# Start of the blocked triangular inverse in the RWKV-7 chunk path, relative to the pair products that feed it through DRAM

A Trainium2 kernel in Tile, reviewed for correctness before it was run.

## The reference

~~~python
import math
import jax, jax.numpy as jnp
from jax import lax
import numpy as np
D_MODEL = 1024
BATCH = 1
SEQ = 512
DEPTH = 1
HEAD_DIM = 64
RWKV_HEADS = 8
ATTN_HEADS = 8
RWKV_WIDTH = RWKV_HEADS * HEAD_DIM
ATTN_WIDTH = ATTN_HEADS * HEAD_DIM
D_MIX = RWKV_WIDTH + ATTN_WIDTH
DECAY_RANK = 64
ICLR_RANK = 64
MOBA_BLOCK = 256
MOBA_TOPK = 3
Q_CHUNK = 32
RMS_EPS = 1e-6
GN_EPS = 64e-5
NEG = -1e30
N_RWKV_COLS = 3 * RWKV_WIDTH + DECAY_RANK + ICLR_RANK
N_ATTN_COLS = 3 * ATTN_WIDTH
D_IN_PROJ = N_RWKV_COLS + N_ATTN_COLS + D_MIX
RWKV_SPLITS = (RWKV_WIDTH, 2 * RWKV_WIDTH, 3 * RWKV_WIDTH, 3 * RWKV_WIDTH + DECAY_RANK)
kernel_name = "hymba_rwkv7_moba_alibi_sandwich"
def rms_norm(x, g):
    xf = x.astype(jnp.float32)
    y = xf * lax.rsqrt(jnp.mean(xf * xf, axis=-1, keepdims=True) + RMS_EPS)
    return (y * g.astype(jnp.float32)).astype(x.dtype)
def _rwkv7_step(S, inp):
    r_t, w_t, k_t, v_t, a_t, b_t = inp
    Sa = jnp.einsum('bhij,bhj->bhi', S, a_t)
    S = S * w_t[:, :, None, :] + Sa[..., None] * b_t[:, :, None, :] + v_t[..., None] * k_t[:, :, None, :]
    y = jnp.einsum('bhij,bhj->bhi', S, r_t)
    return S, y
def rwkv7_time_mix(p, mu, w0, w2, a0, a2, k_k, k_a, r_k, lnx_w, lnx_b):
    B, T, _ = p.shape
    H, N = RWKV_HEADS, HEAD_DIM
    f32 = jnp.float32
    p_prev = jnp.pad(p, ((0, 0), (1, 0), (0, 0)))[:, :T]
    p = p + (p_prev - p) * mu
    r, k, v, wd, ad = jnp.split(p, RWKV_SPLITS, axis=-1)
    w = -jax.nn.softplus(-(w0 + jnp.tanh(wd) @ w2)) - 0.5
    decay = jnp.exp(-jnp.exp(w.astype(f32)))
    a = jax.nn.sigmoid(a0 + ad @ a2)
    kk = (k * k_k).astype(f32).reshape(B, T, H, N)
    kk = kk / jnp.maximum(jnp.linalg.norm(kk, axis=-1, keepdims=True), 1e-12)
    k = k * (1 + (a - 1) * k_a)
    heads = lambda z: z.astype(f32).reshape(B, T, H, N)
    r_h, k_h, v_h, w_h, a_h = heads(r), heads(k), heads(v), heads(decay), heads(a)
    vec_a = -kk
    vec_b = kk * a_h
    tm = lambda z: jnp.moveaxis(z, 1, 0)
    S0 = jnp.zeros((B, H, N, N), f32)
    _, y = lax.scan(_rwkv7_step, S0, (tm(r_h), tm(w_h), tm(k_h), tm(v_h), tm(vec_a), tm(vec_b)))
    y = jnp.moveaxis(y, 0, 1)
    mean = jnp.mean(y, axis=-1, keepdims=True)
    var = jnp.mean(jnp.square(y - mean), axis=-1, keepdims=True)
    y = (y - mean) * lax.rsqrt(var + GN_EPS)
    y = y.reshape(B, T, H * N) * lnx_w.astype(f32) + lnx_b.astype(f32)
    bonus = jnp.sum(r_h * k_h * r_k.astype(f32), axis=-1, keepdims=True) * v_h
    y = y + bonus.reshape(B, T, H * N)
    return y.astype(p.dtype)
def moba_attention(q, k, v):
    B, T, _ = q.shape
    H, Dh, BS = ATTN_HEADS, HEAD_DIM, MOBA_BLOCK
    f32 = jnp.float32
    nb = -(-T // BS)
    tp = nb * BS
    topk = min(MOBA_TOPK, nb)
    C = Q_CHUNK
    nc = T // C
    q = q.reshape(B, T, H, Dh).transpose(0, 2, 1, 3) * (Dh ** -0.5)
    to_heads = lambda z: jnp.pad(z.reshape(B, T, H, Dh).transpose(0, 2, 1, 3),
                                 ((0, 0), (0, 0), (0, tp - T), (0, 0)))
    kp, vp = to_heads(k), to_heads(v)
    kb = kp.reshape(B, H, nb, BS, Dh)
    vb = vp.reshape(B, H, nb, BS, Dh)
    k_mean = jnp.mean(kb.astype(f32), axis=3)
    t_pos = jnp.arange(T)
    q_blk = t_pos // BS
    gate = jnp.einsum('bhtd,bhnd->bhtn', q.astype(f32), k_mean)
    past = jnp.arange(nb)[None, :] < q_blk[:, None]
    gate = jnp.where(past, gate, NEG)
    _, sel = lax.top_k(gate, topk)
    slopes = 2.0 ** (-8.0 * jnp.arange(1, H + 1, dtype=f32) / H)
    q_c = q.reshape(B, H, nc, C, Dh).transpose(2, 0, 1, 3, 4)
    sel_c = sel.reshape(B, H, nc, C, topk).transpose(2, 0, 1, 3, 4)
    b_ix = jnp.arange(B)[:, None, None, None]
    h_ix = jnp.arange(H)[None, :, None, None]
    def chunk(args):
        qc, sc, ci = args
        t = ci * C + jnp.arange(C)
        ob = (ci * C) // BS
        k_sel = kb[b_ix, h_ix, sc]
        v_sel = vb[b_ix, h_ix, sc]
        s_sel = sc[..., None] * BS + jnp.arange(BS)
        lg_sel = jnp.einsum('bhcd,bhcksd->bhcks', qc, k_sel).astype(f32)
        lg_sel = lg_sel - slopes[None, :, None, None, None] * (t[:, None, None] - s_sel).astype(f32)
        valid = jnp.arange(topk)[None, :] < (t // BS)[:, None]
        lg_sel = jnp.where(valid[:, :, None], lg_sel, NEG)
        k_own = lax.dynamic_slice_in_dim(kp, ob * BS, BS, axis=2)
        v_own = lax.dynamic_slice_in_dim(vp, ob * BS, BS, axis=2)
        s_own = ob * BS + jnp.arange(BS)
        lg_own = jnp.einsum('bhcd,bhsd->bhcs', qc, k_own).astype(f32)
        lg_own = lg_own - slopes[:, None, None] * (t[:, None] - s_own[None, :]).astype(f32)
        lg_own = jnp.where(s_own[None, :] <= t[:, None], lg_own, NEG)
        logits = jnp.concatenate([lg_sel.reshape(B, H, C, topk * BS), lg_own], axis=-1)
        prob = jax.nn.softmax(logits, axis=-1)
        p_sel = prob[..., :topk * BS].reshape(B, H, C, topk, BS).astype(vb.dtype)
        p_own = prob[..., topk * BS:].astype(vb.dtype)
        return (jnp.einsum('bhcks,bhcksd->bhcd', p_sel, v_sel)
                + jnp.einsum('bhcs,bhsd->bhcd', p_own, v_own))
    o = lax.map(chunk, (q_c, sel_c, jnp.arange(nc)))
    return o.transpose(1, 0, 3, 2, 4).reshape(B, T, H * Dh)
def setup_inputs(seed: int = 0) -> dict:
    key = jax.random.key(seed)
    ks = jax.random.split(key, 16)
    L, D = DEPTH, D_MODEL
    nrm = jax.random.normal
    return {
        "x": nrm(ks[0], (BATCH, SEQ, D), jnp.float32),
        "g_pre": 1.0 + 0.05 * nrm(ks[1], (L, D), jnp.float32),
        "w_in": nrm(ks[2], (L, D, D_IN_PROJ), jnp.float32) * D ** -0.5,
        "tshift_mu": jax.random.uniform(ks[3], (L, N_RWKV_COLS), jnp.float32),
        "w0": jax.random.uniform(ks[4], (L, RWKV_WIDTH), jnp.float32, -6.0, 1.0),
        "w2": nrm(ks[5], (L, DECAY_RANK, RWKV_WIDTH), jnp.float32) * 0.5 * DECAY_RANK ** -0.5,
        "a0": 0.1 * nrm(ks[6], (L, RWKV_WIDTH), jnp.float32),
        "a2": nrm(ks[7], (L, ICLR_RANK, RWKV_WIDTH), jnp.float32) * 0.5 * ICLR_RANK ** -0.5,
        "k_k": 0.85 + 0.05 * nrm(ks[8], (L, RWKV_WIDTH), jnp.float32),
        "k_a": 1.0 + 0.05 * nrm(ks[9], (L, RWKV_WIDTH), jnp.float32),
        "r_k": 0.1 * nrm(ks[10], (L, RWKV_HEADS, HEAD_DIM), jnp.float32),
        "lnx_w": 1.0 + 0.05 * nrm(ks[11], (L, RWKV_WIDTH), jnp.float32),
        "lnx_b": 0.02 * nrm(ks[12], (L, RWKV_WIDTH), jnp.float32),
        "w_out": nrm(ks[13], (L, D_MIX, D), jnp.float32) * D_MIX ** -0.5,
        "g_post": 1.0 + 0.05 * nrm(ks[14], (L, D), jnp.float32),
    }
def reference(x, g_pre, w_in, tshift_mu, w0, w2, a0, a2, k_k, k_a, r_k, lnx_w, lnx_b, w_out, g_post):
    for l in range(DEPTH):
        h = rms_norm(x, g_pre[l])
        proj = h @ w_in[l]
        p_rwkv = proj[..., :N_RWKV_COLS]
        p_attn = proj[..., N_RWKV_COLS:N_RWKV_COLS + N_ATTN_COLS]
        gates = proj[..., N_RWKV_COLS + N_ATTN_COLS:]
        y_r = rwkv7_time_mix(p_rwkv, tshift_mu[l], w0[l], w2[l], a0[l], a2[l],
                             k_k[l], k_a[l], r_k[l], lnx_w[l], lnx_b[l])
        q, k, v = jnp.split(p_attn, 3, axis=-1)
        y_a = moba_attention(q, k, v)
        y = jnp.concatenate([y_r, y_a], axis=-1) * jax.nn.silu(gates)
        o = y @ w_out[l]
        x = x + rms_norm(o, g_post[l])
    return x
_drawn_inputs = setup_inputs
def setup_inputs(seed=0):
    import zlib
    import numpy as np
    out = dict(_drawn_inputs(seed))
    spreads = {}
    factors = {'w2': 3.408, 'lnx_b': 4.393}
    for name, (base, spread) in spreads.items():
        noise = np.random.default_rng([zlib.crc32(name.encode()), seed]).standard_normal(out[name].shape)
        drawn = base * np.exp(spread * noise) if base else spread * noise
        out[name] = __import__('jax').numpy.asarray(drawn.astype(out[name].dtype))
    for name, factor in factors.items():
        out[name] = (out[name] * factor).astype(out[name].dtype)
    return out
~~~

## The kernel before

This version produced NaN or inf:

~~~text
NonfiniteError: bd_395 has 16384 nan elements, 100%
~~~

~~~python
import math
from contextlib import ExitStack, nullcontext
import concourse.bass as bass
import concourse.tile as tile
from concourse import mybir
from concourse.masks import make_identity
from concourse._compat import with_exitstack
F32 = mybir.dt.float32
F32R = mybir.dt.float32r
I32 = mybir.dt.int32
AF = mybir.ActivationFunctionType
ALU = mybir.AluOpType
AX = mybir.AxisListType
PSUM = bass.MemoryType.PSUM
DRAM = bass.MemoryType.DRAM
T = 512
D = 1024
HD = 64
C = 64
NCH = T // C
NP = 4
NH = 8
KT = D // 128
NB = T // 128
RMS_EPS = 1e-6
GN_EPS = 64e-5
NEG = -1e30
HALF_DECAY = 0.5 * math.exp(-0.5)
MU, W0, A0, KK, KA, LNW, LNB, RK, GP = 0, 13, 17, 21, 25, 29, 33, 37, 41
NPRM = 49
T_BUFS, AT_BUFS = 7, 3
PS = {"p": 2, "s": 3, "c": 2, "r": 1}
WARM = 9
PLAN = "k1 r1 k2 r2 k3 r3 v1 v2 v3 V q0 c0 G4 G5 q1 c1 G6 G7 q2 c2 G0 G1 q3 c3 G2 G3"
MM = 232.0
@with_exitstack
def hybrid_layer(ctx, tc, x, xt, params, ranks, w_in, w_v, w_out, g_post, out):
    nc = tc.nc
    cst = ctx.enter_context(tc.tile_pool(name="cst", bufs=1))
    big = ctx.enter_context(tc.tile_pool(name="big", bufs=1))
    wp = ctx.enter_context(tc.tile_pool(name="wp", bufs=3))
    tp = ctx.enter_context(tc.tile_pool(name="tp", bufs=1))
    sm = ctx.enter_context(tc.tile_pool(name="sm", bufs=2))
    dr = ctx.enter_context(tc.tile_pool(name="dr", bufs=1, space=DRAM))
    pm = ctx.enter_context(tc.tile_pool(name="pm", bufs=2, space=PSUM))
    taken = {}
    def kept(pool, dims, dt, tag, name, bufs):
        t = pool.tile([128, *dims], dt, tag=tag, name=name, bufs=bufs)
        taken.setdefault((id(pool), tag), []).append(t.tensor.name)
        return t
    def slot(tag, *dims, dt=F32):
        return big.tile([128, *dims], dt, tag=tag, name=f"{tag}_{'r' if dt is F32R else 'f'}")
    def ring(tag, bufs, *dims, dt=F32):
        return kept(tp, dims, dt, tag, tag, bufs)
    def t2(*dims):
        return ring("t", T_BUFS, *(dims or (T,)))
    def at(*dims):
        return ring("at", AT_BUFS, *(dims or (T,)))
    def mps(tag="c"):
        return kept(pm, (512,), F32, tag, "ps_" + tag, PS[tag])
    def small(name, *shape, bufs=2):
        return sm.tile([128, *shape], F32, name=name, tag=name, bufs=bufs)
    def acp(out, in_, scale=1.0):
        nc.scalar.activation(out, in_, AF.Copy, scale=scale)
    def vcp(out, in_):
        nc.vector.tensor_copy(out, in_)
    def flat(m):
        return m.rearrange("p a b -> p (a b)")
    def mm(*args, **kw):
        return tc.keep_in_program_order(nc.tensor.matmul(*args, **kw))
    def tr(out, in_):
        return tc.keep_in_program_order(nc.tensor.transpose(out, in_, ident))
    clock, flows = [0.0], []
    def begin(gen):
        ns, wait = next(gen)
        clock[0] += ns
        flows.append([clock[0] + wait, gen])
    def side(limit):
        n = 0
        for f in list(flows):
            while n < limit and f in flows and f[0] <= clock[0]:
                try:
                    ns, wait = next(f[1])
                except StopIteration:
                    flows.remove(f)
                    break
                clock[0] += ns
                f[0] = clock[0] + wait
                n += ns > 0
    def stream(gen, limit=3):
        for ns in gen:
            clock[0] += ns
            side(limit)
    def drain(done=lambda: not flows):
        while not done():
            clock[0] = max(clock[0], min(f[0] for f in flows))
            side(1)
    def load_w(src):
        raw = wp.tile([128, 512], F32, tag="wraw", name="wraw")
        nc.sync.dma_start(raw, src)
        return raw
    xr = [slot(n, 4, T) for n in ("AR1", "BT1")]
    prm = cst.tile([128, NPRM], F32, name="prm")
    nc.sync.dma_start(prm, params)
    wr = [slot(n, 4, T) for n in ("BT0", "BQ")]
    wh, wl = ([slot(f"Am{i + j}", 4, T, dt=F32R) for j in (0, 2)] for i in range(2))
    def load_v(k):
        raw = wp.tile([128, 512], F32, tag="wraw", name="wraw")
        nc.sync.dma_start(raw.rearrange("p (i c) -> p i c", i=2),
                          w_v[:, k // 2, :, 256 * (k % 2):256 * (k % 2) + 256].rearrange("i p c -> p i c"))
        return raw
    def load_x(k):
        nc.sync.dma_start(xr[k // 4][:, k % 4, :], xt[128 * k:128 * k + 128, :])
    def load_first(j, g, c0=0, c1=512):
        for i, n in enumerate(((12, 4), (0, 8))[j]):
            nc.sync.dma_start(wr[j][:, 2 * g + i, c0:c1], w_in[n, :, 512 * g + c0:512 * g + c1])
    load_x(0)
    load_first(0, 0, 0, 128)
    load_x(1)
    load_first(0, 0, 128, 512)
    load_x(2)
    load_x(3)
    load_first(0, 1)
    for k in range(4, KT):
        load_x(k)
    for g in range(2):
        load_first(1, g)
    keep = cst.tile([128, 2 * NCH, 32], mybir.dt.bfloat16, name="keep")
    nc.vector.memset(keep, 1.0)
    nc.vector.memset(keep[:, :, 0:1], 0.0)
    ps = mps()
    for _ in range(WARM):
        mm(ps, flat(keep[:, 0:4]), flat(keep), start=True, stop=True)
    cols = cst.tile([128, 4], F32, name="cols")
    eps = cols[:, 0:1]
    for i, v in enumerate((RMS_EPS, -HALF_DECAY, 0.5, -0.5)):
        nc.vector.memset(cols[:, i:i + 1], v)
    warm = cst.tile([128, 1], F32, name="warm")
    nc.scalar.activation(warm, eps, AF.Sqrt)
    ident = cst.tile([128, 128], F32, name="ident")
    make_identity(nc, ident)
    ones = cst.tile([128, 1], F32, name="ones")
    nc.vector.memset(ones, 1.0)
    bones = t2(128)
    nc.vector.memset(bones, 0.0)
    nc.vector.memset(bones[0:64, 0:64], 1.0)
    nc.vector.memset(bones[64:128, 64:128], 1.0)
    bones_r = cst.tile([128, 128], F32R, name="bones_r")
    nc.vector.tensor_copy(bones_r, bones)
    ends = cst.tile([128, 2], F32, name="ends")
    nc.vector.tensor_copy(ends, bones[:, 0:128:64])
    mask = cst.tile([128, 2, C], mybir.dt.bfloat16, name="mask")
    nc.vector.memset(mask, 1.0)
    for g in range(2):
        for i, op in enumerate((ALU.is_gt, ALU.is_ge)):
            blk = mask[64 * g:64 * g + 64, i, :]
            nc.gpsimd.affine_select(out=blk, in_=blk, pattern=[[1, C]], compare_op=op,
                                    fill=0.0, base=0, channel_multiplier=-1)
    dist = cst.tile([128, 10, 128], mybir.dt.bfloat16, name="dist")
    alibi = cst.tile([128, NH, NB], F32, name="alibi")
    tri = cst.tile([128, 2, 128], mybir.dt.bfloat16, name="tri")
    def attn_constants():
        for b in range(NB):
            o = b * (b + 1) // 2
            nc.gpsimd.iota(dist[:, o:o + b + 1, :], pattern=[[128, b + 1], [1, 128]], base=-256,
                           channel_multiplier=0, allow_small_or_imprecise_dtypes=True)
            nc.gpsimd.affine_select(out=dist[:, o + b, :], in_=dist[:, o + b, :], pattern=[[-1, 128]],
                                    compare_op=ALU.is_ge, fill=256.0 * NEG, base=0, channel_multiplier=1)
        nc.gpsimd.iota(alibi[:, 0, :], pattern=[[128, NB]], base=-256, channel_multiplier=1,
                       allow_small_or_imprecise_dtypes=True)
        for h in range(NH - 1, -1, -1):
            nc.vector.tensor_scalar(alibi[:, h, :], alibi[:, 0, :], 2.0 ** -(h + 1), None, ALU.mult)
        nc.vector.tensor_copy(tri[:, 0, :], ident)
        nc.gpsimd.memset(tri[:, 1, :], NEG)
        nc.gpsimd.affine_select(out=tri[:, 1, :], in_=tri[:, 1, :], pattern=[[-1, 128]], compare_op=ALU.is_gt,
                                fill=0.0, base=0, channel_multiplier=1)
    attn_constants()
    def col(i):
        return prm[:, i:i + 1]
    def halves(raw, eng):
        hi = wp.tile([128, 512], F32R, tag="whi", name="whi")
        lo = wp.tile([128, 512], F32R, tag="wlo", name="wlo")
        acp(hi, raw)
        eng.tensor_sub(lo, raw, hi.bitcast(F32))
        return hi, lo
    parts, todo = {}, []
    def weights(n):
        for m in range(n, min(n + 3, len(todo))):
            if m not in parts:
                src, eng = todo[m]
                parts[m] = halves(load_v(src[1]) if isinstance(src, tuple) else load_w(src), eng)
        return parts[n]
    def product(ps, ws, g, q):
        w, h = ((ws[0], xhi), (ws[1], xhi), (ws[0], xlo))[q]
        for k in range(4):
            mm(ps, w[:, k * 128:(k + 1) * 128], h[4 * g + k], start=(g + q + k == 0), stop=(g == 1 and q == 2 and k == 3))
    xhi_t, xlo_t = slot("xhi", KT, T, dt=F32R), slot("xlo", KT, T, dt=F32R)
    xhi, xlo = [xhi_t[:, k, :] for k in range(KT)], [xlo_t[:, k, :] for k in range(KT)]
    def split_first(j, g, c0=0, c1=512):
        for i in range(2):
            m = 2 * g + i
            acp(wh[j][:, m, c0:c1], wr[j][:, m, c0:c1])
            nc.vector.tensor_sub(wl[j][:, m, c0:c1], wr[j][:, m, c0:c1], wh[j][:, m, c0:c1].bitcast(F32))
    for k in range(KT):
        xk = xr[k // 4][:, k % 4, :]
        if k == 0:
            split_first(0, 0, 0, 128)
        if k == 1:
            split_first(0, 0, 128, 512)
        if k == 4:
            split_first(0, 1)
        nc.scalar.activation(xhi[k], xk, AF.Copy, scale=col(GP + k))
        nc.vector.scalar_tensor_tensor(xlo[k], xk, col(GP + k), xhi[k].bitcast(F32), ALU.mult, ALU.subtract)
    for g in range(2):
        split_first(1, g)
    first = [mps(t) for t in "ppss"]
    def first_two(j, k0=0, k1=KT):
        for k in range(k0, k1):
            for i in range(2):
                m, cs = 2 * (k // 4) + i, slice(k % 4 * 128, k % 4 * 128 + 128)
                for n, (w, h) in enumerate(((wh[j], xhi), (wl[j], xhi), (wh[j], xlo))):
                    mm(first[2 * j + i], w[:, m, cs], h[k], start=(k == 0 and n == 0), stop=(k == KT - 1 and n == 2))
    first_two(0)
    sums = None
    for k in range(KT):
        xk = xr[k // 4][:, k % 4, :]
        sq = t2()
        if k == 0:
            nc.gpsimd.tensor_mul(sq, xk, xk)
        else:
            nc.scalar.activation(sq, xk, AF.Square)
        if k:
            nc.vector.tensor_add(sums, sums, sq)
        else:
            sums = sq
    first_two(1, 0, 2)
    omm = cst.tile([128, 13], F32, name="omm")
    nc.vector.tensor_scalar(omm, prm[:, MU:MU + 13], -1.0, 1.0, ALU.mult, ALU.add)
    hprm = cst.tile([128, 16], F32, name="hprm")
    nc.vector.tensor_scalar(hprm[:, 0:8], prm[:, W0:W0 + 8], 0.5, None, ALU.mult)
    nc.vector.tensor_scalar(hprm[:, 8:12], prm[:, KA:KA + 4], 0.5, None, ALU.mult)
    nc.vector.tensor_scalar(hprm[:, 12:16], prm[:, KA:KA + 4], -0.5, 1.0, ALU.mult, ALU.add)
    ps = mps()
    for b in range(NB):
        mm(ps[:, b:b + 1], sums[:, 128 * b:128 * b + 128], ones, start=True, stop=True)
    ss = small("ss", NB, bufs=1)
    nc.scalar.activation(ss, ps[:, 0:NB], AF.Sqrt, scale=1.0 / D, bias=eps)
    nc.vector.reciprocal(ss, ss)
    rn = t2(NB, 128)
    nc.vector.tensor_copy(rn, ss.unsqueeze(2).to_broadcast([128, NB, 128]))
    first_two(1, 2, 5)
    ps = mps()
    for b in range(NB):
        tr(ps[:, 128 * b:128 * b + 128], rn[:, b, :])
    rinv = cst.tile([128, T], F32, name="rinv")
    acp(rinv, ps)
    def shifted(ps, m):
        t, q = t2(), t2()
        nc.vector.tensor_mul(q, ps, rinv)
        acp(t, q, scale=omm[:, m:m + 1])
        nc.vector.scalar_tensor_tensor(t[:, 1:T], q[:, 0:T - 1], col(MU + m), t[:, 1:T], ALU.mult, ALU.add)
        return t
    def rsqrt(y, x):
        nc.gpsimd.tensor_tensor(y, x, cols[:, 3:4].to_broadcast(list(x.shape)), ALU.pow)
    lw = slot("V", 4, T, dt=F32R)
    la = [ring("qx", 2, T, dt=F32R) for _ in range(2)]
    def ranks_in():
        for i in range(2):
            raw = load_w(ranks[i])
            acp(lw[:, i, :], raw)
            nc.vector.tensor_sub(lw[:, 2 + i, :], raw, lw[:, i, :].bitcast(F32))
    ranks_in()
    first_two(1, 5)
    lt = shifted(first[0], 12)
    nc.scalar.activation(lt[0:64, :], lt[0:64, :], AF.Tanh)
    for i in range(2):
        src = lt[64 * i:64 * i + 64, :]
        acp(la[i][0:64, :], src)
        nc.vector.tensor_sub(la[i][64:128, :], src, la[i][0:64, :].bitcast(F32))
    dec = cst.tile([128, NCH, NP], F32, name="dec")
    bonus = [cst.tile([128, T], F32, name=f"bonus{p}") for p in range(NP)]
    AR, BT = [slot(f"AR{g}", 2, NCH, 2, C) for g in range(2)], [slot(f"BT{g}", 2, NCH, 128) for g in range(2)]
    UV = slot("UV", NCH, NH, HD)
    BKs = slot("BK", 2, NCH, 2, C)
    Am = [slot(f"Am{p}", 2, NCH, 2, C) for p in range(NP)]
    keys, bon, paired = [None] * NP, [None] * NP, [None] * NP
    v3 = lambda t: t.rearrange("p (c t) -> p c t", t=C)
    bd = dr.tile([2, NP, 2 * NCH, 32, 32], F32, name="bd")
    qd = dr.tile([2, NP, 2 * NCH, 32, 32], F32, name="qd")
    td = dr.tile([NP, 2 * NCH, 32, 32], F32, name="td")
    def rwkv_keys(p, ps):
        g, q = p // 2, p % 2
        ar = AR[g][:, q]
        k = shifted(ps, 4 + p)
        sq = t2()
        nc.scalar.activation(sq, k, AF.Square, scale=col(KK + p))
        yield 0, 0
        th = []
        for i in range(2):
            ps = mps()
            for hl in range(2):
                mm(ps, lw[:, 2 * hl + i, 128 * p:128 * p + 128], la[i], start=(hl == 0), stop=(hl == 1))
            t = at() if i else t2()
            nc.scalar.activation(t, ps, AF.Tanh, scale=0.5, bias=hprm[:, 4 * i + p:4 * i + p + 1])
            th.append(t)
        thw, tha = th
        nc.scalar.activation(thw, thw, AF.Identity, scale=-HALF_DECAY, bias=cols[:, 1:2])
        L = t2()
        nc.vector.tensor_tensor_scan(L, flat(keep), thw, 0.0, ALU.mult, ALU.add)
        L4 = L.rearrange("p (c h t) -> p c h t", h=2, t=32)
        hl = small("hl", NCH, 1)
        nc.vector.tensor_copy(hl, L4[:, :, 0, 31:32])
        nc.vector.tensor_tensor(L4[:, :, 0, :], L4[:, :, 0, :], hl.to_broadcast([128, NCH, 32]), ALU.subtract)
        dl = small("dl", NCH, 1)
        nc.vector.tensor_add(dl[:, 0:NCH - 1], L4[:, 0:NCH - 1, 1, 31:32], hl[:, 1:NCH])
        nc.scalar.activation(dec[:, 0:NCH - 1, p:p + 1], dl[:, 0:NCH - 1], AF.Exp)
        E = ring("E", 2, NCH, C + 1)
        nc.scalar.activation(E[:, :, 0:1], hl, AF.Exp, scale=-1.0)
        nc.scalar.activation(E[:, :, 1:C + 1], L.rearrange("p (c t) -> p c t", t=C), AF.Exp)
        en = at()
        nc.scalar.activation(en, L, AF.Exp, scale=-1.0)
        yield 4 * MM, 2500
        ps = mps()
        for b in range(NB):
            mm(ps[:, 2 * b:2 * b + 2], sq[:, 128 * b:128 * b + 128], ends, start=True, stop=True)
        n2 = small("n2", 2, 2 * NB)
        nc.vector.tensor_scalar(n2[:, 0, :], ps[:, 0:2 * NB], 1e-24, None, ALU.max)
        rsqrt(n2[:, 1, :], n2[:, 0, :])
        rn = t2(2 * NB, HD)
        acp(rn, n2[:, 1, :].unsqueeze(2).to_broadcast([128, 2 * NB, HD]))
        yield 900, 2500
        ps = mps()
        for b in range(NB):
            tr(ps[:, 128 * b:128 * b + 128], flat(rn[:, 2 * b:2 * b + 2, :]))
        kkn = at()
        nc.vector.scalar_tensor_tensor(kkn, k, col(KK + p), ps, ALU.mult, ALU.mult)
        BK = BKs[:, q]
        nc.vector.scalar_tensor_tensor(ar[:, :, 0, :], v3(kkn), -1.0, E[:, :, 0:C], ALU.mult, ALU.mult)
        nc.vector.tensor_mul(kkn, kkn, en)
        gk = t2()
        nc.scalar.activation(gk, tha, AF.Identity, scale=hprm[:, 8 + p:9 + p], bias=hprm[:, 12 + p:13 + p])
        nc.vector.tensor_mul(k, k, gk)
        nc.scalar.activation(tha, tha, AF.Identity, scale=0.5, bias=cols[:, 2:3])
        while p > 1 and not paired[p - 2]:
            yield 0, 300
        nc.vector.tensor_mul(BK[:, :, 0, :], v3(kkn), v3(tha))
        nc.vector.tensor_mul(BK[:, :, 1, :], v3(k), v3(en))
        keys[p] = k, E
        yield 900, 0
    def rwkv_pairs(p, ps):
        g, q = p // 2, p % 2
        r = shifted(ps, p)
        yield 0, 0
        while keys[p] is None:
            yield 0, 300
        (k, E), BK = keys[p], BKs[:, q]
        ar, bt, am = AR[g][:, q], BT[g][:, q], Am[p]
        nc.vector.tensor_mul(ar[:, :, 1, :], v3(r), E[:, :, 1:C + 1])
        yield 0, 4000
        msk = flat(mask).unsqueeze(1).to_broadcast([128, 4, 128])
        for c0 in (0, 4):
            ps = mps("r")
            for c in range(4):
                tr(ps[:, 128 * c:128 * c + 128], flat(BK[:, c0 + c]))
            acp(bt[:, c0:c0 + 4, :], ps.rearrange("p (c n) -> p c n", c=4))
            yield 900, 0
            pe = [mps("s") for _ in range(2)]
            for c in range(4):
                for e in range(2):
                    h = slice(64 * e, 64 * e + 64)
                    mm(pe[e][:, 128 * c:128 * c + 128], flat(BK[h, c0 + c]), flat(ar[h, c0 + c]), start=True, stop=True)
            for e in range(2):
                nc.vector.tensor_mul(am[:, e, c0:c0 + 4].rearrange("p c a b -> p c (a b)"),
                                     pe[e].rearrange("p (c n) -> p c n", c=4), msk)
            if c0:
                for hf in range(2):
                    d = slice(32 * hf, 32 * hf + 32)
                    nc.sync.dma_start(bd[hf, p].rearrange("n s t -> s n t"),
                                      am[d, :, :, 0, d].rearrange("s e c t -> s (e c) t"))
                paired[p] = True
            yield 1800, 1000
        nc.vector.scalar_tensor_tensor(r, r, col(RK + p), k, ALU.mult, ALU.mult)
        rk = [ring("kx", 2, T, dt=F32R) for _ in range(2)]
        acp(rk[0], r)
        nc.vector.tensor_sub(rk[1], r, rk[0].bitcast(F32))
        yield 0, 1500
        ps = mps("r")
        for i in range(2):
            mm(ps, bones_r, rk[i], start=(i == 0), stop=(i == 1))
        acp(bonus[p], ps)
        bon[p] = True
        yield 2 * MM, 0
    def rwkv_values(p, ps):
        v = shifted(ps, 8 + p)
        yield 0, 3000
        ps = mps()
        for b in range(NB):
            tr(ps[:, 128 * b:128 * b + 128], v[:, 128 * b:128 * b + 128])
        pv = ps.rearrange("p (b n) -> p b n", b=NB)
        for s in range(2):
            acp(UV[64:128, s:NCH:2, 2 * p:2 * p + 2, :].rearrange("p b e i -> p b (e i)"), pv[64 * s:64 * s + 64])
        while not bon[p]:
            yield 900, 300
        nc.vector.tensor_mul(bonus[p], bonus[p], v)
        yield 900, 0
    ready = {}
    def rwkv_inverse():
        bq = slot("BQ", 2, 1024)
        B, Q = (bq[:, i, :].rearrange("n (s t) -> n s t", t=32) for i in range(2))
        for p in range(NP):
            for hf in range(2):
                n = 64 * hf + 16 * p
                nc.sync.dma_start(bq[n:n + 16, 0, :], bd[hf, p].rearrange("n s t -> n (s t)"))
        yield 0, 4500
        tm = t2()
        nc.vector.tensor_copy(Q, B)
        nc.vector.memset(bq[:, 1, 0:1024:33], 1.0)
        for u in range(1, 31):
            w = 31 - u
            t = tm[:, 0:u * w].rearrange("n (s t) -> n s t", t=w)
            nc.vector.tensor_mul(t, Q[:, 0:u, u:u + 1].to_broadcast([128, u, w]),
                                 B[:, u:u + 1, u + 1:32].to_broadcast([128, u, w]))
            nc.vector.tensor_add(Q[:, 0:u, u + 1:32], Q[:, 0:u, u + 1:32], t)
            yield 0, 800
        nc.sync.dma_start(qd.rearrange("h p n s t -> (h p n) (s t)"), bq[:, 1, :])
        nc.vector.tensor_copy(B[0:64], Q[0:64].rearrange("n s t -> n t s"))
        nc.sync.dma_start(td.rearrange("p n s t -> (p n) (s t)"), bq[0:64, 0, :])
        xq = slot("BK", 2048)[0:64].rearrange("s (p e c t) -> s p e c t", p=NP, e=2, t=32)
        nc.sync.dma_start(xq[0:32].rearrange("s p e c t -> s (p e c) t"), td.rearrange("p n s t -> s (p n) t"))
        for p in range(NP):
            for hf in range(2):
                d = slice(32 * hf, 32 * hf + 32)
                nc.sync.dma_start(Am[p][d, :, :, 0, d].rearrange("s e c t -> s (e c) t"),
                                  qd[hf, p].rearrange("n s t -> s n t"))
        yield 0, 7000
        for g in range(2):
            px = mps().rearrange("s (q c t) -> s q c t", q=2, t=32)
            for q in range(2):
                for c in range(NCH):
                    for e in range(2):
                        mm(px[64 * e + 32:64 * e + 64, q, c, :], Am[2 * g + q][0:32, e, c, 0, 32:64],
                           xq[0:32, 2 * g + q, e, c, :], start=True, stop=True)
            for e in range(2):
                (acp, vcp)[e](xq[32:64, 2 * g:2 * g + 2, e], px[64 * e + 32:64 * e + 64])
        yield 2600, 500
        for g in range(2):
            px = mps().rearrange("s (q c t) -> s q c t", q=2, t=32)
            for q in range(2):
                for c in range(NCH):
                    for e in range(2):
                        mm(px[64 * e:64 * e + 32, q, c, :], xq[32:64, 2 * g + q, e, c, :],
                           Am[2 * g + q][32:64, e, c, 0, 32:64], start=True, stop=True)
            for q in range(2):
                for e in range(2):
                    (acp, vcp)[e](Am[2 * g + q][0:32, e, :, 0, 32:64], px[64 * e:64 * e + 32, q])
        ready["inverse"] = True
        yield 2600, 800
    heads = [(h, h // 2, h % 2) for h in range(NH)]
    yt = [None]
    def rwkv_chain():
        while not ready.get("inverse"):
            yield 0, 500
        yt[0] = slot("BK", NB, NH, HD)
        rows = lambda i: slice(64 * i, 64 * i + 64)
        lo, hi = rows(0), rows(1)
        def values_in(c):
            ry = mps("s").rearrange("p (h i) -> p h i", i=HD)
            for s in range(2):
                for h, p, e in heads:
                    mm(ry[rows(s), h, :], Am[p][hi, e, c, s, :], UV[hi, c, h, :], start=(h == 0), stop=False,
                       skip_group_check=True)
            return ry
        def to_state(c):
            d = mps().rearrange("p (q i) -> p q i", i=HD)[:, 0:NP]
            for h, p, e in heads:
                mm(d[rows(e), p, :], BT[p // 2][hi, p % 2, c, rows(e)], UV[hi, c, h, :], start=(p == 0), stop=False,
                   skip_group_check=True)
            return d
        ry = values_in(0)
        yield 1200, 0
        P = None
        for c in range(NCH):
            uv, last = UV[:, c], c == NCH - 1
            if c:
                for s in range(2):
                    for h, p, e in heads:
                        mm(ry[rows(s), h, :], AR[p // 2][rows(e), p % 2, c, s, :], P[rows(e), p, :], start=False,
                           stop=(s == 0 and h == NH - 1), skip_group_check=True)
            acp(uv[lo, 0:4], ry[lo, 0:4])
            vcp(uv[lo, 4:8], ry[lo, 4:8])
            yield 1200 * (c > 0), 700
            u = mps().rearrange("p (q i) -> p q i", i=HD)[:, 0:NP]
            for h, p, e in heads:
                mm(u[rows(e), p, :], Am[p][lo, e, c, 0, :], uv[lo, h, :], start=True, stop=True)
            acp(uv[lo, 0:8:2], u[lo])
            vcp(uv[lo, 1:8:2], u[hi])
            if not last:
                d = to_state(c)
            yield 600 + 600 * (not last), 600
            if not last:
                for h, p, e in heads:
                    mm(d[rows(e), p, :], BT[p // 2][lo, p % 2, c, rows(e)], uv[lo, h, :], start=False,
                       stop=(p == NP - 1), skip_group_check=True)
                Pn = ring("E", 2, NCH * (C + 1))[:, 0:NP * HD].rearrange("p (q i) -> p q i", i=HD)
                if c:
                    nc.vector.tensor_add(Pn, d, P)
                nc.vector.tensor_mul(Pn, Pn if c else d, dec[:, c, :].unsqueeze(2).to_broadcast([128, NP, HD]))
                P = Pn
            for h, p, e in heads:
                mm(ry[hi, h, :], Am[p][lo, e, c, 1, :], uv[lo, h, :], start=False, stop=(h == NH - 1),
                   skip_group_check=True)
            acp(yt[0][rows(c % 2), c // 2], ry[hi])
            if not last:
                ry = values_in(c + 1)
            yield 2400, 200
        ready["chain"] = True
        yield from rwkv_norm()
    def rwkv_norm():
        y = yt[0].rearrange("p b h i -> p (b h) i")
        s, mean = small("gn", 2, 32, bufs=1), small("mean", 32, bufs=1)
        for i in range(4):
            hs = slice(8 * i, 8 * i + 8)
            nc.vector.tensor_reduce(mean[:, hs], y[:, hs], AX.X, ALU.add)
            nc.vector.tensor_scalar(mean[:, hs], mean[:, hs], 1.0 / HD, None, ALU.mult)
            nc.vector.tensor_sub(y[:, hs], y[:, hs], mean[:, hs].unsqueeze(2).to_broadcast([128, 8, HD]))
            sq = t2(8, HD)
            nc.scalar.activation(sq, y[:, hs], AF.Square)
            nc.vector.tensor_reduce(s[:, 0, hs], sq, AX.X, ALU.add)
            nc.vector.tensor_scalar(s[:, 0, hs], s[:, 0, hs], 1.0 / HD, GN_EPS, ALU.mult, ALU.add)
            rsqrt(s[:, 1, hs], s[:, 0, hs])
            yield 0, 3000
            nc.vector.tensor_mul(y[:, hs], y[:, hs], s[:, 1, hs].unsqueeze(2).to_broadcast([128, 8, HD]))
        yield 0, 3000
        for p in range(NP):
            ps = mps("r")
            for b in range(NB):
                tr(ps[:, 128 * b:128 * b + 128], flat(yt[0][:, b, 2 * p:2 * p + 2, :]))
            yn = t2()
            nc.scalar.activation(yn, ps, AF.Identity, scale=col(LNW + p), bias=col(LNB + p))
            nc.vector.tensor_add(bonus[p], yn, bonus[p])
            yield 900, 2500
        ready["out"] = True
    V = [None]
    def attn_v(loads):
        V[0] = slot("V", NB, NH, 66)
        nc.gpsimd.memset(V[0][:, :, :, 64:65], 1.0)
        ps = [mps(t) for t in "sssr"]
        for k in range(KT):
            hi, lo = weights(loads + k)
            for j, (w, h) in enumerate(((hi, xhi), (lo, xhi), (hi, xlo))):
                for b in range(NB):
                    mm(ps[b], h[k][:, 128 * b:128 * b + 128], w, start=(k + j == 0), stop=(k == KT - 1 and j == 2))
                yield 4 * MM
        for b in range(NB):
            acp(V[0][:, b, :, 0:64], ps[b].rearrange("p (h d) -> p h d", d=HD), scale=ss[:, b:b + 1])
    qk, later = [None] * NP, {}
    def attn_q(p, ps):
        if p in (0, 3):
            u = slot("BQ", 4, T, dt=F32R)
        else:
            if p == 1:
                later["UV"] = slot("UV", 8, T, dt=F32R)
            u = later["UV"][:, 4 * p - 4:4 * p, :]
        qb, kb = [u[:, 0, :], u[:, 1, :]], [u[:, 2, :], u[:, 3, :]]
        if p % 2:
            t = slot("BT0", 4, T, dt=F32R)
            qx, kx = [t[:, 0, :], t[:, 1, :]], [t[:, 2, :], t[:, 3, :]]
        else:
            qx = [ring("qx", 2, T, dt=F32R) for _ in range(2)]
            kx = [ring("kx", 2, T, dt=F32R) for _ in range(2)]
        qk[p] = qx, kx, qb, kb
        q = t2()
        nc.vector.tensor_mul(q, ps, rinv)
        for e in range(2):
            nc.gpsimd.memset(qb[e][64:65, :].bitcast(F32), 0.0)
            nc.gpsimd.memset(kb[e][64:65, :].bitcast(F32), 1.0)
            hh, ll = slice(64 * e, 64 * e + 64), slice(64 - 64 * e, 128 - 64 * e)
            sc = 0.125 * 2.0 ** (2 * p + e + 1)
            acp(qx[e][hh, :], q[hh, :], scale=sc)
            nc.vector.scalar_tensor_tensor(qx[e][ll, :], q[hh, :], sc, qx[e][hh, :].bitcast(F32), ALU.mult, ALU.subtract)
            acp(qb[e][0:64, :], q[hh, :], scale=sc)
    def attn_k(p, ps):
        qx, kx, qb, kb = qk[p]
        k = t2()
        nc.vector.tensor_mul(k, ps, rinv)
        for e in range(2):
            hh, ll = slice(64 * e, 64 * e + 64), slice(64 - 64 * e, 128 - 64 * e)
            acp(kx[e][hh, :], k[hh, :])
            nc.vector.tensor_sub(kb[e][0:64, :], k[hh, :], kx[e][hh, :].bitcast(F32))
            acp(kx[e][ll, :], kx[e][hh, :].bitcast(F32))
        begin(attn_pair(p))
    yhi, ylo = [None] * 2, [None] * 2
    def attn_pair(p):
        qx, kx, qb, kb = qk[p]
        while not ready.get("chain"):
            yield 0, 500
        if p == 0:
            t = slot("BT1", 4, T, dt=F32R)
            yhi[1] = [t[:, i, :] for i in range(4)]
        yield 0, 2000
        m = small("mx", 2, NB)
        for e in range(2):
            for b in range(NB):
                n, ts = (b + 1) * 128, slice(128 * b, 128 * b + 128)
                ps = mps("s")
                mm(ps[:, 0:n], qx[e][:, ts], kx[e][:, 0:n], start=True, stop=False)
                mm(ps[:, 0:n], qb[e][0:65, ts], kb[e][0:65, 0:n], start=False, stop=True)
                i = b * (b + 1) // 2
                nc.vector.tensor_tensor_reduce(at()[:, 0:n], ps[:, 0:n], dist[:, i:i + b + 1, :].rearrange("p j s -> p (j s)"),
                                               -1.0, 3.0e38, ALU.add, ALU.min, m[:, e, b:b + 1])
                if b % 2:
                    yield (350, 800)[b // 2], 600
        for e in range(2):
            ps = mps("r")
            for b in range(NB):
                tr(ps[0:1, 128 * b:128 * b + 128], m[:, e, b:b + 1])
            acp(qb[e][64:65, :], ps[0:1, :])
            yield 250, 100
        yn = t2(NB, 2, HD)
        for e in range(2):
            h = 2 * p + e
            po = mps()[:, 0:NB * 66].rearrange("p (b n) -> p b n", n=66)
            PT = [None] * NB
            def times_values(j):
                for b in range(j, NB):
                    mm(po[:, b, 0:65], PT[j][:, 128 * (b - j):128 * (b - j) + 128], V[0][:, j, h, 0:65],
                       start=(j == 0 and b == 0), stop=(j == b), skip_group_check=True)
            for j in range(NB):
                n, cs = T - 128 * j, slice(128 * j, 128 * j + 128)
                ps = mps("s")
                mm(ps[:, 0:n], kx[e][:, cs], qx[e][:, 128 * j:T], start=True, stop=False)
                mm(ps[:, 0:n], kb[e][0:65, cs], qb[e][0:65, 128 * j:T], start=False, stop=False)
                mm(ps[:, 0:128], tri[:, 0, :], tri[:, 1, :], start=False, stop=True)
                PT[j] = t2()
                nc.scalar.activation(PT[j][:, 0:n], ps[:, 0:n], AF.Exp, scale=2.0 ** -(h + 1), bias=alibi[:, h, j:j + 1])
                yield 2 * MM * n / T + 80, 0
                if j:
                    times_values(j - 1)
                    yield 220 * (NB - j + 1), 0
            yield 0, 600
            times_values(NB - 1)
            rs = small("rs", NB)
            nc.vector.reciprocal(rs, po[:, :, 64])
            nc.vector.tensor_mul(yn[:, :, e, :], po[:, :, 0:64], rs.unsqueeze(2).to_broadcast([128, NB, HD]))
            yield 220, 0
        while ("G", p + 4) not in ready or (p == 0 and not ready.get("out")):
            yield 0, 500
        yield 0, 1500
        if ylo[1] is None:
            t = slot("BK", 4, T, dt=F32R)
            ylo[1] = [t[:, i, :] for i in range(4)]
        ps = mps("r")
        for b in range(NB):
            tr(ps[:, 128 * b:128 * b + 128], flat(yn[:, b]))
        gated(NP + p, ps)
        ready["attn"] = p
        yield 900, 0
    gate = [None] * 8
    def gates(i, ps):
        if i == 4:
            later["G"] = slot("yt0", 2, T)
        if i in (4, 5):
            t = later["G"][:, i - 4, :]
        else:
            n = (i - 6) % 8
            if n % 4 == 0:
                later["AR"] = slot(f"AR{n // 4}", 4, T)
            t = later["AR"][:, n % 4, :]
        gate[i] = t
        q = t2()
        nc.vector.tensor_mul(q, ps, rinv)
        nc.scalar.activation(t, q, AF.Tanh, scale=0.5)
        nc.vector.scalar_tensor_tensor(t, t, 1.0, q, ALU.add, ALU.mult)
        ready["G", i] = True
    def gated(i, src):
        y = at()
        nc.vector.scalar_tensor_tensor(y, src, 0.5, gate[i], ALU.mult, ALU.mult)
        acp(yhi[i // 4][i % 4], y)
        nc.vector.tensor_sub(ylo[i // 4][i % 4], y, yhi[i // 4][i % 4].bitcast(F32))
    who, wlo = [None] * 4, [None] * 4
    def wout(k):
        if who[k // 2] is None:
            who[k // 2] = slot(f"Am{(k // 2 + 2) % 4}", 2, 1024, dt=F32R)
            if k > 3:
                if "WL" not in later:
                    later["WL"] = slot("UV", 2, 2, 1024, dt=F32R)
                wlo[k // 2] = later["WL"][:, k // 2 - 2]
            else:
                wlo[k // 2] = slot(("BQ", "BT0")[k // 2], 2, 1024, dt=F32R)
        for n in range(2):
            cs = slice(512 * n, 512 * n + 512)
            raw = load_w(w_out[0, 128 * k:128 * k + 128, cs])
            hi, lo = who[k // 2][:, k % 2, cs], wlo[k // 2][:, k % 2, cs]
            acp(hi, raw)
            (nc.gpsimd, nc.vector)[n].tensor_sub(lo, raw, hi.bitcast(F32))
    def out_weights():
        while ready.get("attn", -1) < 2:
            yield 0, 500
        for k in range(4, 8):
            wout(k)
            yield 0, 2500
        while ready.get("attn", -1) < 3:
            yield 0, 500
        for k in range(4):
            wout(k)
            yield 0, 2500
    col0 = {"k": 512, "r": 0, "v": 1024, "q": 1664, "c": 2176, "G": 3200}
    take = {"k": lambda p, ps: begin(rwkv_keys(p, ps)), "r": lambda p, ps: begin(rwkv_pairs(p, ps)),
            "v": lambda p, ps: begin(rwkv_values(p, ps)), "q": attn_q, "c": attn_k, "G": gates}
    order = PLAN.split()
    base = []
    for name in order:
        base.append(len(todo))
        if name == "V":
            todo.extend((("V", k), nc.gpsimd) for k in range(KT))
        else:
            c0 = col0[name[0]] + 128 * int(name[1])
            todo.extend((w_in[c0 // 128, :, 512 * g:512 * g + 512], nc.gpsimd) for g in range(2))
    def projections():
        for name, n in zip(order, base):
            if name == "V":
                drain(lambda: all(paired) and all(bon))
                yield from attn_v(n)
                continue
            ps = mps("p")
            for g in range(2):
                ws = weights(n + g)
                for q in range(3):
                    product(ps, ws, g, q)
                    yield 4 * MM
            take[name[0]](int(name[1]), ps)
            if name == "r3":
                begin(rwkv_inverse())
                begin(rwkv_chain())
                begin(out_weights())
    begin(rwkv_keys(0, first[1]))
    begin(rwkv_pairs(0, first[2]))
    begin(rwkv_values(0, first[3]))
    stream(projections())
    drain(lambda: ready.get("attn", -1) == 3 and ready.get("out"))
    for ys, tag in ((yhi, "xhi"), (ylo, "xlo")):
        t = slot(tag, KT, T, dt=F32R)
        ys[0] = [t[:, i, :] for i in range(4)]
    for p in range(NP):
        gated(p, bonus[p])
    drain()
    gpb = slot("yt0", 1024)
    nc.sync.dma_start(gpb, g_post.to_broadcast([128, 1024]))
    xb = x[0].rearrange("(b p) d -> p b d", p=128)
    pieces = [(b, c) for b in range(NB) for c in ((0, 512), (512, 1024))][:-1] + [(NB - 1, (512, 768)), (NB - 1, (768, 1024))]
    acc = [None] * len(pieces)
    def half(i, g):
        b, cs = pieces[i][0], slice(*pieces[i][1])
        if g:
            acc[i] = mps("spcspcspc"[i])[:, 0:cs.stop - cs.start]
        n = 0
        for y, ws in ((yhi, who), (ylo, who), (yhi, wlo)):
            for k in range(4 * g, 4 * g + 4):
                mm(acc[i], y[g][k % 4][:, 128 * b:128 * b + 128], ws[k // 2][:, k % 2, cs], start=(g == 1 and n == 0),
                   stop=(g == 0 and n == 11))
                n += 1
    half(0, 1)
    half(1, 1)
    n = 0
    for b in range(NB):
        st = small("st", 5)
        mine = [i for i in range(len(pieces)) if pieces[i][0] == b]
        xs = [load_w(xb[:, b, 512 * n:512 * n + 512]) for n in range(2)]
        os = [at() for _ in range(2)]
        for j, i in enumerate(mine):
            if i + 2 < len(pieces):
                half(i + 2, 1)
            half(i, 0)
            cs = slice(*pieces[i][1])
            w, ps = cs.stop - cs.start, acc[i]
            sq = t2()
            nc.scalar.activation(sq[:, 0:w], ps, AF.Square, accum_out=st[:, j:j + 1])
            if j == len(mine) - 1:
                nc.vector.tensor_reduce(st[:, 3:4], st[:, 0:len(mine)], AX.X, ALU.add)
            nc.vector.tensor_mul(os[cs.start // 512][:, cs.start % 512:cs.start % 512 + w], ps, gpb[:, cs])
        nc.scalar.activation(st[:, 3:4], st[:, 3:4], AF.Sqrt, scale=1.0 / D, bias=eps)
        nc.vector.reciprocal(st[:, 3:4], st[:, 3:4])
        for i in mine:
            cs = slice(*pieces[i][1])
            n, ls = cs.start // 512, slice(cs.start % 512, cs.start % 512 + cs.stop - cs.start)
            nc.vector.scalar_tensor_tensor(os[n][:, ls], os[n][:, ls], st[:, 3:4], xs[n][:, ls], ALU.mult, ALU.add)
            nc.sync.dma_start(out[0, 128 * b:128 * b + 128, cs], os[n][:, ls])
    writer = {}
    for ins in nc.cur_bb.bb.instructions:
        for o in getattr(ins, "outs", ()):
            ap = getattr(o, "bass_ap", None)
            if ap is not None:
                writer.setdefault(ap.tensor.name, ins)
    order = {n: i for i, n in enumerate(writer)}
    for names in taken.values():
        names = sorted(names, key=order.get)
        for a, b in zip(names, names[1:]):
            tc.add_manual_dep(writer[b], writer[a].name,
                              mybir.DependencyInfo(mybir.DependencyClass.NoSync, mybir.DependencyReason.DATA),
                              reason="buffers in order")
_INS = ['x', 'xt', 'params', 'ranks', 'w_in', 'w_v', 'w_out', 'g_post']
_OUTS = [((1, 512, 1024), 'float32')]
def laid_out(x, g_pre, w_in, tshift_mu, w0, w2, a0, a2, k_k, k_a, r_k, lnx_w, lnx_b, **rest):
    import numpy as np
    vectors = [tshift_mu, w0, a0, k_k, k_a, lnx_w, lnx_b, r_k, g_pre]
    w = np.asarray(w_in)[0].reshape(KT, 128, -1, 128)
    wv = np.asarray(w_in)[0, :, 2688:3200].reshape(4, 2, 128, 2, 256)
    w2, a2 = np.asarray(w2)[0], np.asarray(a2)[0]
    return dict(rest, x=x,
                xt=np.asarray(x)[0].T,
                params=np.concatenate([np.asarray(v).reshape(-1, 128) for v in vectors]).T,
                ranks=np.stack([np.concatenate([w2, w2]), np.concatenate([a2, a2])]),
                w_in=w.transpose(2, 1, 0, 3).reshape(-1, 128, D),
                w_v=wv.transpose(3, 0, 2, 1, 4).reshape(2, 4, 128, 512))
def kernel(**inputs):
    import numpy as _np
    import concourse.bacc as _bacc
    import concourse.tile as _tile
    from concourse import mybir as _mybir
    from concourse.bass_utils import run_bass_kernel_spmd as _run
    nc = _bacc.Bacc("TRN2", target_bir_lowering=False, num_devices=1)
    inputs = laid_out(**inputs)
    arrays, args = {}, []
    for name in _INS:
        a = _np.ascontiguousarray(inputs[name])
        arrays[f"in_{name}_dram"] = a
        args.append(nc.dram_tensor(f"in_{name}_dram", a.shape, _mybir.dt.from_np(a.dtype), kind="ExternalInput").ap())
    for i, (shape, dtype) in enumerate(_OUTS):
        dt = _mybir.dt.from_np(_np.dtype(dtype))
        args.append(nc.dram_tensor(f"out_{i}_dram", shape, dt, kind="ExternalOutput").ap())
    with _tile.TileContext(nc) as tc:
        hybrid_layer(tc, *args)
    r = _run(nc, [arrays], core_ids=[0])
    got = tuple(r.results[0][f"out_{i}_dram"] for i in range(len(_OUTS)))
    return got[0]
~~~

## The change

The inverse of the 64x64 unit-triangular chunk matrices is done as 32x32 diagonal blocks. They are gathered through the DRAM tile `bd` into one 128-row SBUF tile and solved there on the Vector engine. The generator that emits this work now polls until every head pair has emitted its products and its copies into `bd`. Only then does it take the `BQ` slot and emit the gathering loads. The rest of the schedule, from write-back through chunk recurrence to attention and output projection, is left as it was.

~~~diff
--- before.py
+++ after.py
@@ -404,8 +404,10 @@
         nc.vector.tensor_mul(bonus[p], bonus[p], v)
         yield 900, 0
     ready = {}
     def rwkv_inverse():
+        while not all(paired):
+            yield 0, 300
         bq = slot("BQ", 2, 1024)
         B, Q = (bq[:, i, :].rearrange("n (s t) -> n s t", t=32) for i in range(2))
         for p in range(NP):
             for hf in range(2):
~~~

## The check

The check is the build for the chip, then a run in the instruction-level simulator with its race detector on. The run must end, and the outputs must be finite and agree with the reference within bounds. The ways it can end:

A. it passes
B. a data race: two accesses to the same memory (SBUF, PSUM or DRAM) that nothing orders, a PSUM bank conflict among them
C. a semaphore race: a wait that different increments can meet, or an increment or clear that is not ordered with a wait and can change what the wait sees
D. deadlock or hang: instructions wait on each other for ever, whether the build finds the cycle, the simulator stops, or the run times out
E. NaN or inf turns up in an output or on the way
F. wrong values: finite, but they differ from the reference by more than the check allows
G. a read of memory that was never written or still holds another tile's data, or an access out of bounds
H. the build refuses the kernel: no space, an operand or instruction that the hardware rules do not allow, or a check of the builder such as low-precision accumulation
I. the chip stops the program with an error

## The review, before the run

**Cause of the old failure.** `begin(rwkv_inverse())` runs the generator to its first yield as soon as `r3` is taken. `rwkv_pairs(3)` has then emitted only its shift, so the loads of `bd[hf, 3]` precede their writes in program order. 16384 elements is 16·32·32, one `bd[hf, p]` slice. Tile cannot order a read after a write not yet traced.

**New order.** `paired[p] = True` follows both `nc.sync.dma_start(bd[hf, p]...)` calls. On the model clock `paired[3]` is set in the second step of `v2`, near 82.8 µs. The inverse comes later in the same `side` call, so all eight loads follow all eight stores. The poll cannot stick, because the pair flows do not depend on the inverse.

**`BQ`.** The raw weights `wr[1]` are long finished. The 30 recurrence steps run at about one per projection step and end at step 23 of `V`. The last uses of `bq` (`qd`, `td`) come at step 24. `attn_q(0)` takes `BQ` six projection steps later. Safe.

**`BK`.** `xq` follows all pair work. `yt[0]` follows the last matmul on `xq`. `ylo[1]` waits for `ready["out"]`. Safe.

**Least trusted place: `UV`.** The delay moves the recurrence by about seven projection steps.
- Its steps go one per projection step. Chunk 0's second step falls on `c0` step 4, so chunk 7's second and third fall on `c1` steps 1 and 2.
- `attn_q(1)`, which takes `slot("UV", 8, T, dt=F32R)`, is emitted before those two. Before the change the recurrence ended at `q1` step 1, ahead of it.
- So a one-buffer tag gets a new tile's first write while the old tile still has accesses to come: `acp(uv[lo, 0:8:2], u[lo])` and the last `ry[hi]` matmuls.
- The new tile must wait for a release that depends on every old accessor. A deadlock needs those accessors to depend on the new tile.
- They need one `c` bank, `Am`, old `uv`, and PE program order behind the first `c1` products. Those products need a `p` bank, freed by `G5`'s `tensor_mul`, and weight parts prefetched during `q1`. None touches new `UV`.
- Only `q` of `attn_q(1)`, and possibly `k` of `attn_k(1)`, stay held among seven `t` buffers. No ring's first write is blocked. Other ready work may pass the stalled memset and copies, so no cycle appears.

**`BT0`, `AR0`, later slots.** The last `BT` reads are chunk 6's, before `attn_q(1)`. `AR0` goes to `G6` after the recurrence. `attn_q(2)` comes just after pair 0 ends, so the `qx` and `kx` rings are free. `q3` reuses `BQ` and `BT0` after pairs 0 and 1. `wout` waits on `ready["attn"]`.

**`t` ring.** During pairs 0 and 1 the peak is about six live: two `yn`, two `PT`, one norm tile, one projection tile.

**Inverse algebra.** `Q[s,t] += Q[s,u]·B[u,t]` for s<u<t, with a unit diagonal, gives (I−N)⁻¹. `tm` needs at most 15·16=240 columns. `td` holds Q1 transposed. The first matmul gives (Q1·N12)ᵀ and the second Q1·N12·Q2, copied over N12. The lower block stays zero from the mask. Decay spans about 32·0.607=19.4 in log on each side, so products stay finite before masking.

**Coverage.** The loads fill rows 64·hf+16·p+n, all 128. `qd` and `td` are written whole before they are read. `xq` is read only in rows 0–63, all written.

**PSUM.** In `px` each matmul starts its own group over disjoint columns of a quadrant and nothing accumulates. In `ry` and `d`, `start` is set only on the first matmul per 64-row half, the shared-bank idiom of the Trainium skill's "PSUM — Partial Sum Buffer". Tile orders the paired ACT and DVE reads.

**Build rules.** No operand or shape changed, and the earlier version got as far as the simulator.

**Remaining risk.** Nothing past the gather was exercised by the failed run, and the `UV` overlap relies on the scheduler passing blocked work.

A 0.60, B 0.04, C 0.01, D 0.16, E 0.04, F 0.09, G 0.03, H 0.02, I 0.01

Forecast: A

## The result

The version failed with a data race.

~~~text
PsumBankConflict: PSUM bank conflict (core 0): PE WRITE(ps_c_1728) and the earlier PE WRITE(ps_c_1728) both use PSUM bank 1, partitions 0-31, and nothing orders them: the earlier instruction is PE instruction #801 and engine PE is only synchronized with PE instructions through #794. PSUM collision: two Tensor Engine matmuls from different row tiles (stationary operands at SBUF partitions 64 and 0, tiling mode 64x64) write the same PSUM bank quadrant (partitions 0-63 and 0-63) without ordering. The PE array runs different row tiles of one tiling mode concurrently; on trn2 this is NRT error 1004 (PSUM_COLLISION) at 4 or more fp32 columns per matmul and silently wrong sums at 1-2 columns. Order the two with a semaphore wait, or put them on different banks. (neuron-cc's scheduler fences such pairs, in a pass concourse does not run; Tile serializes the accesses to each PSUM bank.)
Prior Instruction I-1735 :  PE Matmult out=[dt.float32@ps_c_1728_set+192:[[512, 64], [1, 64]]] in=[dt.float32@UV_f_389_set+262528:[[4096, 64], [1, 64]], dt.float32@BT1_f_388_set+132096:[[2048, 64], [1, 64]]] start_tensor_calc=False stop_tensor_calc=False tile_size=(64, 64) tile_position=(64, 0) 
Current Instruction I-1741 :  PE Matmult wait:S[Activation_49]>=162 out=[dt.float32@ps_c_1728_set:[[512, 64], [1, 64]]] in=[dt.float32@UV_f_389_set:[[4096, 64], [1, 64]], dt.float32@BT0_f_387_set:[[2048, 64], [1, 64]]] start_tensor_calc=False stop_tensor_calc=False tile_size=(64, 64) tile_position=(0, 0) 
~~~

## The repair

A later version passed the same check. Against the failing version:

~~~diff
--- before.py
+++ after.py
@@ -466,39 +466,38 @@
         rows = lambda i: slice(64 * i, 64 * i + 64)
         lo, hi = rows(0), rows(1)
         def values_in(c):
-            ry = mps("s").rearrange("p (h i) -> p h i", i=HD)
-            for s in range(2):
+            ry = [mps("ss"[e] if c % 2 == 0 else "sr"[e])[:, 0:NP * HD].rearrange("p (q i) -> p q i", i=HD) for e in range(2)]
+            for s in (1, 0):
                 for h, p, e in heads:
-                    mm(ry[rows(s), h, :], Am[p][hi, e, c, s, :], UV[hi, c, h, :], start=(h == 0), stop=False,
+                    mm(ry[e][rows(s), p, :], Am[p][hi, e, c, s, :], UV[hi, c, h, :], start=(p == 0), stop=False,
                        skip_group_check=True)
             return ry
-        def to_state(c):
-            d = mps().rearrange("p (q i) -> p q i", i=HD)[:, 0:NP]
-            for h, p, e in heads:
-                mm(d[rows(e), p, :], BT[p // 2][hi, p % 2, c, rows(e)], UV[hi, c, h, :], start=(p == 0), stop=False,
-                   skip_group_check=True)
-            return d
         ry = values_in(0)
         yield 1200, 0
         P = None
         for c in range(NCH):
             uv, last = UV[:, c], c == NCH - 1
             if c:
-                for s in range(2):
+                for s in (1, 0):
                     for h, p, e in heads:
-                        mm(ry[rows(s), h, :], AR[p // 2][rows(e), p % 2, c, s, :], P[rows(e), p, :], start=False,
-                           stop=(s == 0 and h == NH - 1), skip_group_check=True)
-            acp(uv[lo, 0:4], ry[lo, 0:4])
-            vcp(uv[lo, 4:8], ry[lo, 4:8])
-            yield 1200 * (c > 0), 700
-            u = mps().rearrange("p (q i) -> p q i", i=HD)[:, 0:NP]
+                        mm(ry[e][rows(s), p, :], AR[p // 2][rows(e), p % 2, c, s, :], P[rows(e), p, :], start=False,
+                           stop=(s == 0 and p == NP - 1), skip_group_check=True)
+            acp(uv[lo, 0:8:2], ry[0][lo])
+            vcp(uv[lo, 1:8:2], ry[1][lo])
+            if not last:
+                d = mps()[:, 0:NP * HD].rearrange("p (q i) -> p q i", i=HD)
+                for h, p, e in heads:
+                    mm(d[rows(e), p, :], BT[p // 2][hi, p % 2, c, rows(e)], UV[hi, c, h, :], start=(p == 0), stop=False,
+                       skip_group_check=True)
+            yield 1200 * (c > 0) + 600, 400
+            u = mps()[:, 0:NP * HD].rearrange("p (q i) -> p q i", i=HD)
             for h, p, e in heads:
                 mm(u[rows(e), p, :], Am[p][lo, e, c, 0, :], uv[lo, h, :], start=True, stop=True)
             acp(uv[lo, 0:8:2], u[lo])
             vcp(uv[lo, 1:8:2], u[hi])
             if not last:
-                d = to_state(c)
-            yield 600 + 600 * (not last), 600
+                rn = values_in(c + 1)
+            yield 600 + 1200 * (not last), 100
             if not last:
                 for h, p, e in heads:
                     mm(d[rows(e), p, :], BT[p // 2][lo, p % 2, c, rows(e)], uv[lo, h, :], start=False,
@@ -509,12 +508,12 @@
                 nc.vector.tensor_mul(Pn, Pn if c else d, dec[:, c, :].unsqueeze(2).to_broadcast([128, NP, HD]))
                 P = Pn
             for h, p, e in heads:
-                mm(ry[hi, h, :], Am[p][lo, e, c, 1, :], uv[lo, h, :], start=False, stop=(h == NH - 1),
+                mm(ry[e][hi, p, :], Am[p][lo, e, c, 1, :], uv[lo, h, :], start=False, stop=(p == NP - 1),
                    skip_group_check=True)
-            acp(yt[0][rows(c % 2), c // 2], ry[hi])
-            if not last:
-                ry = values_in(c + 1)
-            yield 2400, 200
+            for e in range(2):
+                acp(yt[0][rows(c % 2), c // 2, e:8:2], ry[e][hi])
+            ry = None if last else rn
+            yield 1200, 700
         ready["chain"] = True
         yield from rwkv_norm()
     def rwkv_norm():
~~~

## Which parts matter

Each of these was run through the same check:

- only the part of the repair at lines 487 to 494 (from `for s in range(2):`) of the failing version: was refused by the build ("IndexError: slice (Some(0), Some(64), None) for dimension 0 is out of range [0, 8] for [8, 64] /   line 746, in hybrid_layer: stream(projections()) /   line 93, in stream: side(limit)")
- only the part of the repair at lines 512 to 517 (from `mm(ry[hi, h, :], Am[p][lo, e, c, 1, :], uv[lo, h, :], start=False, sto`) of the failing version: was refused by the build ("IndexError: too many indices for AP: access pattern is 2-dimensional, but 3 were indexed /   line 741, in hybrid_layer: stream(projections()) /   line 93, in stream: side(limit)")
- the repair without its part at lines 469 to 480 (from `ry = mps("s").rearrange("p (h i) -> p h i", i=HD)`) of the failing version: was refused by the build ("IndexError: slice (Some(0), Some(64), None) for dimension 0 is out of range [0, 8] for [8, 64] /   line 746, in hybrid_layer: stream(projections()) /   line 93, in stream: side(limit)")

## Why

**The two instructions.** Both write `ps_c_1728`, and the offsets identify them.
- A row of `UV` is `NCH*NH*HD` = 8·8·64 = 4096 elements. The prior matmul reads `UV` at 262528 = 64·4096 + 384, which is partition 64, chunk 0, head 384/64 = 6.
- A row of `BT1` is 2·8·128 = 2048 elements. Its offset 132096 = 64·2048 + 1024 is partition 64, `q` = 1, chunk 0, so `p` = 3 and `e` = 0. The output offset 192 = 3·64 agrees. This is head 6 of `to_state(0)`.
- The current matmul reads `UV` at 0 and `BT0` at 0 and writes offset 0. It is head 0 of `mm(d[rows(e), p, :], BT[p // 2][lo, p % 2, c, rows(e)], uv[lo, h, :], start=False,` in chunk 0.

**The fault.** One accumulation in `d` comes from two row tiles. `to_state` contracts over `hi` (partitions 64–127, row tile 64). The later matmuls contract over `lo` (partitions 0–63, row tile 0). For `e` = 0 both write partitions 0–63 of one bank, and disjoint columns do not help.

**Why nothing orders them.** PE program order is eight `u` matmuls, then the eight of `to_state`, then, after a yield in which `projections` emits a step of four product matmuls (the ids I-1737 to I-1740 fit them), the `lo` ones. Head 6 is the seventh of `to_state`. If it is #801, the first is #795 and the last `u` matmul is #794.

The current instruction waits only on the ScalarE count, for `acp(uv[lo, 0:8:2], u[lo])`. That copy waited for the `u` matmuls. The wait therefore proves PE done through #794 and says nothing of #795 to #802. `mm` fixes program order only, and row tiles of one tiling mode may run concurrently.

**Relation to the change.** The added poll does not touch these lines. The earlier version stopped with NaN at the `bd` gather, ahead of the chain. The poll let the run get far enough to meet the conflict.

**What removes it.** The repair deletes `to_state` and emits the `hi` part of `d` before the `u` matmuls. The same ScalarE wait now implies that the `hi` part has finished, because it precedes `u` in PE order. This is a cure: the writes are really ordered, through an existing data dependency.

**The rest of the repair.** By the same rule `ry` would conflict from chunk 1 on (not run).
- The `AR` loop alternates `rows(e)` between row tiles 0 and 64 inside one bank and one half.
- `values_in(c + 1)` uses row tile 64 and is emitted after the `d` matmuls on which `P` depends, so the wait for `P` does not cover it.

The repair gives `ry` one bank per `e`, so each bank receives `AR` writes from one row tile. It also emits `rn = values_in(c + 1)` before the `lo` part of `d`, so the wait for `P` covers it. Two chunks are live at once, needing three `s` banks and one `r` bank, which matches `PS`.

The indexing of the copies into `uv` and `yt` follows from that split. The changed yield numbers move the model clock, and with it the place of these matmuls among those of other flows in PE program order; they put no wait between the two row tiles. Swapping `s` to `(1, 0)` does not bear on the reported pair.

**Not settled.** All three part runs ended in an IndexError, because `ry` was still built as one tile while the repaired lines index it as a list of two. They show that the `ry` parts belong together in shape and nothing about the race. No run tries the move of `d` alone. It should remove the reported pair (not run), and the `ry` conflicts should then be next (not run). The evidence also does not say why the builder put no wait between the two writes.

## On a chip

Only when the two matmuls overlap in time. The Trainium skill's page "PSUM — Partial Sum Buffer" records that two TensorE writes from different row tiles of one tiling mode into one bank and quadrant raise error 1004 at four or more fp32 columns, and each of these writes 64. Nothing shown measures whether they overlap on a given run; a projection step of four matmuls is emitted between the two, so overlap of this very pair is not certain.

## The review in hindsight

The miss is in the PSUM paragraph: "In `ry` and `d`, `start` is set only on the first matmul per 64-row half, the shared-bank idiom". That step checked only the accumulate flags. The next sentence, "Tile orders the paired ACT and DVE reads", checked only collisions between engines. Neither sentence considers two PE writes into one bank from different row tiles.

The contraction slices would have shown the fault: `UV[hi, c, h, :]` in `to_state` against `uv[lo, h, :]` in the later `d` matmuls, both into `d[rows(e), p, :]`. Tracing the wait on `uv[lo]` back to the `u` matmuls, which stand before `d = to_state(c)`, shows that it cannot cover `to_state`. The `AR` loop has the same pattern, with `rows(e)` alternating inside one `ry`.

The least-trusted place went to `UV`, with 0.16 on deadlock and 0.04 on a race. The account of the old NaN holds up: the run got past the gather into the chain. The remark that nothing past the gather had been exercised was right and should have led to a closer audit of the chain's PE writes.

## What to carry to other kernels

When one PSUM bank collects matmuls whose operands start at different partitions, list the row tile of each write; two different row tiles of one tiling mode on the same quadrants need a real ordering, and PE program order is not one. Work out which PE instruction each wait proves finished, and place the earlier row tile's writes before it or give each row tile its own bank and add the partial sums afterwards where they belong to one accumulation. When a change removes an early failure, audit the code that the failed run never reached as if it were new.
